# A change to a kernel

A Trainium2 kernel in raw Bass. Each change is traced through the code before it is run; then its result is given, and at the end why.

## The inputs

From the reference program:

~~~python
D_MODEL = 2048
BATCH = 1
SEQ = 256
DEPTH = 1
CHUNK = 64
HG_HEADS = 8
HG_DK = 128
HG_DV = 128
HG_WIDTH = HG_HEADS * HG_DV
AT_HEADS = 16
AT_DH = 64
AT_WIDTH = AT_HEADS * AT_DH
LEFT_CHUNKS = 8
BAND = (LEFT_CHUNKS + 1) * CHUNK
REL_CLIP = 256
N_REL = 2 * REL_CLIP + 1
D_FF = 4 * D_MODEL
N_BRANCH = 2
EPS = 1e-6
D_IN = 4 * HG_WIDTH + 3 * AT_WIDTH + N_BRANCH * D_MODEL
SPLIT_POINTS = (HG_WIDTH, 2 * HG_WIDTH, 3 * HG_WIDTH, 4 * HG_WIDTH,
                4 * HG_WIDTH + AT_WIDTH, 4 * HG_WIDTH + 2 * AT_WIDTH, 4 * HG_WIDTH + 3 * AT_WIDTH)
GRID_W = 64
GM_GROUPS = 8
GM_HEAD = 128
GM_WIDTH = GM_GROUPS * GM_HEAD
CHUNK_2 = 128
NA_HEADS = 16
NA_HEAD_DIM = 64
NA_WIDTH = NA_HEADS * NA_HEAD_DIM
NA_KR = 8
NA_KC = 16
IN_COLS = 2 * GM_WIDTH + 3 * NA_WIDTH + N_BRANCH * D_MODEL
D_FF_2 = 5504
CONV_W = 3
RMS_EPS = 1e-6
LN_EPS = 1e-5
NEG_INF = -1e30
_drawn_inputs = setup_inputs
def setup_inputs(seed=0):
    out = dict(first_inputs(seed))
    for name, value in second_inputs(seed + 1).items():
        if name != "x":
            out[name + "_2"] = value
    return out
def setup_inputs(seed=0):
    import zlib
    import numpy as np
    out = dict(_drawn_inputs(seed))
    spreads = {}
    factors = {'hg_norm_w': 6.794,
     'rel_bias': 5.947,
     'norm_mix_w': 4.459,
     'gm_ln_b_2': 8.0,
     'conv_b_2': 8.0,
     'norm_mlp_w': 8.0}
    for name, (base, spread) in spreads.items():
        noise = np.random.default_rng([zlib.crc32(name.encode()), seed]).standard_normal(out[name].shape)
        drawn = base * np.exp(spread * noise) if base else spread * noise
        out[name] = __import__('jax').numpy.asarray(drawn.astype(out[name].dtype))
    for name, factor in factors.items():
        out[name] = (out[name] * factor).astype(out[name].dtype)
    return out
~~~

## The kernel

This version passes the check below. Parts that the changes do not touch are left out, as marked.

~~~python
from contextlib import ExitStack
import concourse.bass as bass
import numpy as np
from concourse import mybir
F32 = mybir.dt.float32
F32R = mybir.dt.float32r
BF16 = mybir.dt.bfloat16
ALU = mybir.AluOpType
ACT = mybir.ActivationFunctionType
AX_X = mybir.AxisListType.X
ds = bass.ds
P = 128
T = 256
NT = T // P
D = 2048
KD = D // P
HEADS = 8
WIDTH = HEADS * P
# ... lines 19 to 30 left out
SLOTS = 5
LEAD = 4
# ... lines 33 to 38 stand in the diff
class Phase:
    def __init__(self, name, before, iters, blocks, tiles, crosses, shapes=None):
        self.name, self.iters, self.blocks, self.tiles, self.crosses = name, iters, blocks, tiles, crosses
# ... lines 42 to 50 left out
    def block(self, i, b):
        return self.base + self.blocks * i + b
    def tile(self, i, t):
        return self.tbase + self.tiles * i + t
    def cross(self, i, c):
        return self.cbase + self.crosses * i + c
    def slot(self, i, b):
        return self.block(i, b) % SLOTS
# ... lines 59 to 61 left out
        kt, cols = self.shapes.get(b, (KB, P))
# ... lines 63 to 66 left out
    def __init__(self, kind, group, t, value=0, half=0):
        self.kind, self.group, self.t, self.value, self.half = kind, group, t, value, half
# ... lines 69 to 87 left out
FFN = ffn_steps()
# ... lines 89 to 92 left out
def down_units(step):
    nk = FF2 % KB if step.group < 0 else KB
# ... lines 95 to 107 stand in the diff
    out, before = {}, None
    for name, iters, blocks, tiles, crosses, shapes in plan:
        before = out[name] = Phase(name, before, iters, blocks, tiles, crosses, shapes)
    return out
class Link:
    def __init__(self, eng, sem):
        self.eng, self.sem, self.k = eng, sem, 0
    def __call__(self, ins):
        self.k += 1
        ins.then_inc(self.sem, 1)
# ... lines 118 to 121 left out
):
    ph = phases()
    last_phase = ph["ffn2last"]
    with ExitStack() as ctx:
        def sb(name, shape, dt=F32):
            return ctx.enter_context(nc.sbuf_tensor(name, shape, dt))
        def psum(name):
            return ctx.enter_context(nc.psum_tensor(name, [P, 512], F32))
        def sem(name):
            return ctx.enter_context(nc.semaphore(name))
        w_raw = [sb(f"w_raw{s}", [P, BLOCK]) for s in range(SLOTS)]
        w_hi = [sb(f"w_hi{s}", [P, BLOCK], F32R) for s in range(SLOTS)]
        w_lo = [sb(f"w_lo{s}", [P, BLOCK], F32R) for s in range(SLOTS)]
        hT = sb("hT", [P, KD, T])
        XU = sb("XU", [P, KD, 2 * T], F32R)
        XY = sb("XY", [P, KD, 2 * T], F32R)
        G = sb("G", [P, 2 * KD, T])
        Gf = G[:, :, :].rearrange("p a t -> p (a t)")
        U = G[:, 0:KD, :]
        squares = G[:, KD:2 * KD, :]
        masks = sb("masks", [P, 2 * LEVELS + 1, P], BF16)
        ident = sb("ident", [P, P])
        ones = sb("ones", [P, P])
        cols = sb("cols", [P, P])
        convc = sb("convc", [P, 4, 2 * FF2])
        small = sb("small", [P, 64])
        HS = sb("HS", [P, 4, 4, P])
        work = sb("work", [P, 9, T + 2])
        cross = sb("cross", [P, 2, T])
        rs = sb("rs", [P, T])
# ... lines 152 to 162 left out
        acc = [psum("acc0"), psum("acc1")]
        acc_first = psum("acc_first")
        psE, psA, psT, psS, psX = (psum(n) for n in ("psE", "psA", "psT", "psS", "psX"))
        C_MIX1, C_MLP1, C_FIN1, C_MIX2, C_FFN2, C_FIN2, C_LB, C_LNG, C_LNB = 0, 16, 32, 48, 64, 80, 96, 112, 120
# ... lines 167 to 169 left out
        mix_rs, mix_ln = small[:, 24:27], small[:, 28:31]
        tok_r1, tok_ln, tok_ms, tok_rs = (small[:, 40 + 2 * n:42 + 2 * n] for n in range(4))
# ... lines 172 to 174 left out
        def head_value(kind, i):
            if i == HEADS - 1:
                return (v_nat, av_nat)[kind][:, :, :]
            return G[:, KD + 2 * i + kind, :].rearrange("p (a n) -> p a n", a=NT)
        def near_value(i):
# ... lines 180 to 187 stand in the diff
            return work[:, n, 0:T]
        KQ = HS[:, 0, :, :].rearrange("p a t -> p (a t)")
# ... lines 190 to 194 left out
        def score_columns(a, x):
            near = P if x == 1 else T
# ... lines 197 to 201 left out
        four_banks = [acc[0], acc[1], psT, psX]
# ... lines 203 to 212 left out
        def token_part(a, c):
            return Gf[:, a * D + c * CHUNK:a * D + (c + 1) * CHUNK]
        def on_last_chunk(name, step):
# ... lines 216 to 226 stand in the diff
            return (i * 2 + group) * KB + (0 if name.startswith("ffn1") else FF2 % KB)
        def ring_half(group, n):
            return group % 2 * KB + n
        landed = [sem(f"landed{s}") for s in range(SLOTS)]
        hi_done, lo_ready, w_used = sem("hi_done"), sem("lo_ready"), sem("w_used")
        acc_free, cross_ready = sem("acc_free"), sem("cross_ready")
# ... lines 233 to 241 left out
        def S(name):
            if name not in names:
                names[name] = sem(name)
            return names[name]
        TILE_CREDIT = 2
        block = ctx.enter_context(nc.Block())
        @block.sync
        def _(sp):
# ... lines 250 to 258 left out
            def load_x(q):
                sp.dma_start(hT[:, 2 * q:2 * q + 2, :], x_t[:, 2 * q:2 * q + 2, :]).then_inc(x_in[q], 16)
            def side(name, i, b):
                if name == "heads1" and b == 4:
                    offset = i * (2 * N_REL) + 1
                    sp.wait_ge(S("scores_read1"), i * 2)
                    sp.dma_start(bias[:, :, :], bass.AP(tensor=rel_bias.tensor, offset=offset,
                                                        ap=[[1, P], [N_REL, 2], [1, NREL_COLS]])).then_inc(S("bias1_in"), 16)
                if name == "ffn1last" and b == 0:
                    sp.dma_start(HS[:, 0:2, :, :].rearrange("p a b c -> p (a b c)"), w_s_t).then_inc(S("ws_in"), 16)
                    sp.dma_start(HS[:, 2:4, :, :].rearrange("p a b c -> p (a b c)"),
                                 bass.AP(tensor=mix_bias.tensor, offset=0, ap=[[0, P], [1, WIDTH]])).then_inc(S("bs_in"), 16)
                    sp.dma_start(kTop[:, 0:64], window).then_inc(S("bs_in"), 16)
                    sp.wait_ge(S("mz_ready1"), KD)
                    sp.dma_start(Gf[:, 0:2 * WIDTH],
                                 bass.AP(tensor=norm_rows.tensor, offset=0, ap=[[0, P], [1, 2 * WIDTH]])).then_inc(S("bs_in"), 16)
                if name == "ffn2first" and b == 0:
                    sp.wait_ge(S("mz_ready2"), KD)
                    sp.dma_start(final_row, bass.AP(tensor=norm_rows.tensor, offset=2 * WIDTH, ap=[[0, P], [1, D]])).then_inc(S("bs_in"), 16)
                if name == "heads2" and b == 4:
                    offset = i * (2 * RPB_R * RPB_C) + RPB_BACK
                    sp.wait_ge(S("scores_read2"), i * 2)
# ... lines 281 to 303 left out
        def _(pe):
            def products(p, i, b, bank, X, k0, first, last, nk=KB, col=0, width=P, operand=None, ks=None, used=1):
                s = p.slot(i, b)
                hi = w_hi[s][:, 0:nk * width].rearrange("p (k n) -> p k n", k=nk)
                lo = w_lo[s][:, 0:nk * width].rearrange("p (k n) -> p k n", k=nk)
                ks = range(nk) if ks is None else ks
                if col == 0 and ks[0] == 0:
                    pe.wait_ge(lo_ready, p.block(i, b) - RAW + 1)
                def high(k):
                    return nc.tensor.matmul(bank[:, :], hi[:, k, col:col + P], X[:, k0 + k, :],
                                            start=first and k == 0, stop=last and k == nk - 1 and k % 2 == 1,
                                            skip_group_check=True)
                def low(k):
                    return nc.tensor.matmul(bank[:, 0:T], lo[:, k, col:col + P], X[:, k0 + k, 0:T],
                                            start=False, stop=last and k == nk - 1 and k % 2 == 0, skip_group_check=True)
                for k in ks:
                    if operand is not None:
                        pe.wait_ge(*operand(k0 + k))
                    if k % 2 == 0:
                        high(k)
                        done = low(k)
                    else:
                        low(k)
                        done = high(k)
                if col + P == width and used:
                    done.then_inc(w_used, used)
            def value_products(p, b, X, banks, ready, turn=False):
# ... lines 331 to 335 left out
                for k in range(2):
                    pe.wait_ge(*ready(k0 + k))
                    if turn:
                        pe.wait_ge(S("x_turned"), (k0 + k) // 4 + 1)
                    for a in range(NT):
                        bank, first, last = banks[a], k0 + k == 0, k0 + k == KD - 1
                        x_hi, x_lo = (X[:, k0 + k, T * n + a * P:T * n + (a + 1) * P] for n in range(2))
                        if a and turn:
                            x_hi, x_lo = XY[:, k0 + k, 0:P], XY[:, k0 + k, P:T]
                        nc.tensor.matmul(bank[:, :], x_hi, hi[:, k, :], start=first, stop=False, skip_group_check=True)
# ... lines 346 to 351 stand in the diff
                    pe.wait_ge(u_ready, 2 * b + k + 1)
                    for a in range(NT):
                        done = nc.tensor.matmul(banks[a][:, :], U[:, 2 * b + k, a * P:(a + 1) * P],
                                                w_raw[b][:, k * CHUNK:(k + 1) * CHUNK],
                                                start=b + k == 0, stop=False, skip_group_check=True)
                done.then_inc(w_used, 1)
            def token_sums(n, col):
                for a in range(NT):
                    done = nc.tensor.matmul(psT[:, col + a:col + a + 1], sqacc[:, n, a * P:(a + 1) * P], ones[:, 0:1],
                                            start=True, stop=True)
                return done
            def one_by_one(s, base):
                return lambda k: (s, base + k + 1)
            def bank_free(p, i, t):
                pe.wait_ge(acc_free, p.tile(i, t) - 1 + TILE_CREDIT)
# ... lines 367 to 370 left out
            for b in range(p.blocks):
# ... lines 372 to 378 left out
                if b == 9:
                    pe.wait_ge(S("sq_first"), 2)
                    token_sums(0, 0)
                    nc.tensor.matmul(psT[:, NT:NT + 1], sqacc[:, 1, 0:P], ones[:, 0:1], start=True, stop=True).then_inc(S("tok_sum"), 1)
# ... lines 383 to 396 stand in the diff
                def job(i):
                    pe.wait_ge(S("kq_ready"), (LEVELS + 1) * i + n + 1)
# ... lines 399 to 401 left out
                    done = nc.tensor.matmul(bank[:, 0:P], HS[:, 3, 0, :], hs_view(P, [[2 * z, nb], [P + z, 2], [1, z]]), start=True, stop=True)
                    if n == 0:
                        for a in range(NT):
                            done = nc.tensor.matmul(bank[:, (a + 1) * P:(a + 2) * P], HS[:, 0, 3 * a, :], HS[:, 2, a, :],
# ... lines 406 to 460 left out
            after1 = {
# ... lines 462 to 470 left out
                16: [scan_out, prob_transposes(1)],
# ... lines 472 to 506 stand in the diff
                two = p.name.startswith("ffn2")
                back = 1 if p.name.endswith("first") and t < (2 if two else 4) else 2 if two else 3
                pe.wait_ge(acc_free, p.tile(i, t) - back + TILE_CREDIT)
            def ffn(name, i, X, A, ready, operand=None, sums=0):
                p, tile, waited = ph[name], 0, set()
# ... lines 512 to 574 left out
            def mix(i):
# ... lines 576 to 584 left out
                done.then_inc(S("mix_full"), 1)
            after2 = {
# ... lines 587 to 589 left out
                13: [attend(2)],
# ... lines 591 to 597 stand in the diff
            for i in range(ph["ffn2"].iters):
                ffn("ffn2", i, XU, XY, S("act2_ready"))
            ffn("ffn2last", 0, XU, XY, S("act2_ready"))
            last = [(b, s) for b, s in enumerate(FFN["ffn2last"]) if on_last_chunk("ffn2last", s)]
            for b, s in last:
                done = token_downs(last_phase, 0, b, s, XY, (0,), 0)
            done.then_inc(S("first_half"), 1)
# ... lines 605 to 607 left out
        def _(act):
# ... lines 609 to 612 left out
            def round_block(p, i, b):
                c = b + LEAD
                if p is last_phase and c >= p.blocks:
                    return
                s, n = p.slot(i, c), (p.size(c) if c < p.blocks else BLOCK)
                act.wait_ge(landed[s], p.landed(i, c))
                if p.block(i, c) >= RAW + SLOTS:
                    act.wait_ge(w_used, p.block(i, c) - SLOTS + 1)
                act.activation(w_hi[s][:, 0:n], w_raw[s][:, 0:n], ACT.Copy).then_inc(hi_done, 1)
            def copy_cross(p, i, c, b, bank):
                act.wait_ge(w_used, p.block(i, b) + 1)
                act.activation(cross[:, p.cross(i, c) % 2, :], bank[:, T:2 * T], ACT.Copy).then_inc(cross_ready, 1)
# ... lines 625 to 649 left out
            for b in range(p.blocks):
# ... lines 651 to 674 left out
                if b == 19:
                    act.wait_ge(S("masks_in"), 16)
                    act.activation(masks[:, :, :].rearrange("p a b -> p (a b)"), Gf[:, 0:(2 * LEVELS + 1) * P], ACT.Copy).then_inc(S("masks_set"), 1)
                if b in (15, 23, 31):
                    act.wait_ge(w_used, p.block(0, b) + 1)
                    for a in range(NT):
                        value_tile(b // 8, a)
            def round_next(p, i, b):
                if b + 1 < p.blocks:
                    round_block(p, i, b + 1)
                elif i + 1 < p.iters:
# ... lines 686 to 691 stand in the diff
            def softmax_exp(a, nk, x, i):
                act.wait_ge(S(f"max_ready{x}"), i * 2 + a + 1)
                for h in range(2):
                    ins = act.activation(probs[:, a, h, 0:nk], probs[:, a, h, 0:nk], ACT.Exp,
                                         bias=soft[:, 1, a, h:h + 1], accum_out=soft[:, 2, a, h:h + 1])
                    ins.then_inc(S(f"exp_done{x}"), 1)
            def evac_pT(h, x, i):
                n = 3 if x == 1 else 4
                act.wait_ge(S(f"pT_full{x}"), i * 2 + h + 1)
                if h == 0:
                    act.activation(pT[:, 0:n, :], psT[:, 0:n * P], ACT.Copy).then_inc(S(f"pT_ready{x}"), 1)
                else:
                    act.activation(wk(6), psX[:, 0:T], ACT.Copy).then_inc(S(f"pT_ready{x}"), 1)
                    act.activation(wk(7)[:, 0:(n - 2) * P], psX[:, T:n * P], ACT.Copy).then_inc(S(f"pT_ready{x}"), 1)
            def high_of_attention(x, i, X):
                act.wait_ge(S(f"attended{x}"), i + 1)
                act.activation(X[:, ds(i + HEADS, 1), 0:T], psS[:, 0:T].rearrange("p (a t) -> p a t", a=1),
                               ACT.Copy).then_inc(S(f"ybh_ready{x}"), 1)
            for i in range(p.iters):
                for b in range(p.blocks):
# ... lines 712 to 719 stand in the diff
                    if b and b % 2 == 0 and b not in (14, 16):
# ... lines 721 to 742 left out
                    if b == 17:
# ... lines 744 to 746 left out
                        act.activation(wk(5), wk(5), ACT.Exp, scale=-0.5).then_inc(S("o_rstd"), 1)
                        act.wait_ge(S("ya_z1"), i + 1)
# ... lines 749 to 784 stand in the diff
                operand_tile(KD + j, XY, j, fm2[:, j:j + 1], p, 0, j)
                if j:
                    act.wait_ge(sq2_added, j)
                act.activation(sqb[:, 1, :], hT[:, j, :], ACT.Square,
                               scale=cols[:, C_FIN1 + j:C_FIN1 + j + 1]).then_inc(sq2_ready, 1)
# ... lines 790 to 833 left out
            for b in range(p.blocks):
# ... lines 835 to 844 left out
                if b in (23, 31):
                    act.wait_ge(w_used, p.block(0, b) + 1)
                    for a in range(NT):
# ... lines 848 to 850 left out
                        ins.then_inc(S("av_out"), 1)
                if b in (7, 15):
                    act.wait_ge(S("tok_mean"), 2)
                    act.wait_ge(w_used, p.block(0, b) + 1)
                    for a in range(NT):
                        act.activation(values(a)[:, c * CHUNK:(c + 1) * CHUNK], val_banks[c][a][:, :], ACT.Gelu_apprx_tanh,
                                       scale=tok_rs[:, a:a + 1], accum_out=val_sum[:, 2 * c + a:2 * c + a + 1]).then_inc(S("gv_ready"), 1)
            p = ph["heads2"]
            round_block(p, 0, 0)
# ... lines 860 to 868 stand in the diff
                    if b == 6:
                        act.wait_ge(S("ya_z2"), i + 1)
                        act.activation(XU[:, ds(i, 1), 0:T], work[:, 1:2, 0:T], ACT.Copy).then_inc(S("yah_ready2"), 1)
# ... lines 872 to 877 left out
                        evac_pT(1, 2, i)
# ... lines 879 to 885 stand in the diff
                g = chunk_number("ffn2last", 0, FF2 // KB - 1, c)
# ... lines 887 to 940 left out
        def _(pool):
            def add_square(n):
                pool.wait_ge(sq_ready, n + 1)
                nc.gpsimd.tensor_tensor(sqacc[:, 0, :], sqacc[:, 0, :], sqb[:, 0, :], ALU.add).then_inc(sq_added, 1)
                pool.wait_ge(sq_added, n + 1)
# ... lines 946 to 951 left out
            def out_projection(name, n0):
# ... lines 953 to 960 stand in the diff
            pool.wait_ge(stat_done, 2)
            clear_sums()
            p = ph["ffn1last"]
            for b in range(p.blocks):
                add_square(KD + b)
                pool.wait_ge(sq2_ready, b + 1)
                nc.gpsimd.tensor_tensor(sqacc[:, 1, :], sqacc[:, 1, :], sqb[:, 1, :], ALU.add).then_inc(sq2_added, 1)
# ... lines 968 to 972 left out
        def _(dve):
            link = Link(dve, dve_step)
            V = nc.vector
            def mark(ins, s, value):
                ins.then_inc(s, 1)
                dve.wait_ge(s, value)
            def low_part(p, i, b):
                c = b + LEAD
                if p is last_phase and c >= p.blocks:
                    return
                s, n = p.slot(i, c), (p.size(c) if c < p.blocks else BLOCK)
                dve.wait_ge(hi_done, p.block(i, c) - RAW + 1)
                V.tensor_tensor(w_lo[s][:, 0:n], w_raw[s][:, 0:n], w_hi[s][:, 0:n].bitcast(F32),
                                ALU.subtract).then_inc(lo_ready, 1)
            def tile_sum(p, i, c, b, t, bank, dst):
                dve.wait_ge(cross_ready, p.cross(i, c) + 1)
                mark(V.tensor_tensor(dst, bank[:, 0:T], cross[:, p.cross(i, c) % 2, :], ALU.add), acc_free,
                     p.tile(i, t) + 1 + TILE_CREDIT)
# ... lines 991 to 1097 left out
            for i in range(p.iters):
                for b in range(p.blocks):
# ... lines 1100 to 1104 left out
                    if 0 <= n < LEVELS - 1:
                        next_spans(n)
# ... lines 1107 to 1113 stand in the diff
                        scaled_tile(p, i, 0, b, 0, bank, wk(0), S("hf_z"), i + 1)
                    if b == 2:
# ... lines 1116 to 1134 left out
                    if b == 14:
                        softmax_back(0, P, 1, i)
                        softmax_back(1, T, 1, i)
                        low_part(p, i, b)
# ... lines 1139 to 1153 stand in the diff
                    if b == 17:
                        low_of_attention(1, i, XY)
                        dve.wait_ge(S("o_rstd"), i + 1)
                        link(V.tensor_tensor(wk(0), wk(0), wk(5), ALU.mult))
                        mark(V.tensor_tensor(wk(0), wk(0), wk(3), ALU.mult), S("ya_z1"), i + 1)
# ... lines 1159 to 1183 stand in the diff
                link(V.tensor_tensor(h, bank[:, 0:T].rearrange("p (a t) -> p a t", a=1), h, ALU.add))
                mark(V.tensor_tensor(h, bank[:, T:2 * T].rearrange("p (a t) -> p a t", a=1), h, ALU.add), acc_free,
                     p.tile(i, t) + 1 + TILE_CREDIT)
            def low_operand(n, X, j, wcol):
# ... lines 1188 to 1205 stand in the diff
                for b, s in enumerate(FFN[name]):
                    low_part(p, i, b)
                    bank = ffn_bank(p, i, tile)
                    if s.kind == "up" and s.half:
                        tile_sum(p, i, c, b, tile, bank, wk(0))
                        link(V.tensor_tensor(wk(0), wk(0), rs[:, :], ALU.mult))
                        n, at = made(name, i, s.group) + s.t, ring_half(s.group, s.t)
# ... lines 1213 to 1267 left out
            p = ph["heads2"]
            for i in range(p.iters):
# ... lines 1270 to 1276 stand in the diff
                        scaled_tile(p, i, 1, b, 1, bank, wk(7), S("k_z2"), i + 1)
                    if b == 5:
                        scaled_tile(p, i, 2, b, 2, bank, wk(6), S("qk_ready2"), i + 1)
                    if b == 6:
# ... lines 1281 to 1290 left out
                        for h in range(2):
                            part = bias[:, h, :].rearrange("p (j k) -> p j k", k=64)
                            link(V.tensor_tensor(part, part, kTop[:, 0:64].rearrange("p (a k) -> p a k", a=1).to_broadcast([P, 6, 64]), ALU.add))
# ... lines 1294 to 1315 stand in the diff
                    link(V.memset(work[:, val, edge:edge + 1], 0.0))
            dve.wait_ge(rs_ready, 4)
# ... lines 1318 to 1374 left out
            for a in range(NT):
# ... lines 1376 to 1384 left out
                for part in (Gf[:, a * D:a * D + OUT_ACT], final_last[:, a * CHUNK:(a + 1) * CHUNK]):
                    V.tensor_scalar(part, part, small[:, 6 + a:7 + a], None, ALU.mult).then_inc(S("out_scaled0"), 1)
# ... lines 1387 to 1414 stand in the diff
        if step.kind == "up":
            return part(a["w_up"][0], step.half * BLOCK, KB, first + step.t * P)
        return part(a["w_down"][0], first, KB, step.t * P)
    first = 0 if step.group < 0 else (FF2 % KB) * P + (i * 2 + step.group) * BLOCK
# ... lines 1419 to 1465 left out
~~~

## The check

Each version is built for the chip and then run in the instruction-level simulator with its race detector on. The run must end, and the outputs must be finite and agree with the reference within bounds. A version can fail by a data race, a semaphore race, a deadlock, NaN or inf, wrong values, a read of memory that it has not written, or a refusal by the build. The simulator fills memory that was never written with NaN and refuses most reads of bytes that still belong to an earlier tile. The race detector takes semaphore waits and drains, with what follows from them, as order. Queue order serves between TensorE's matmuls and transposes, except in the row-tile case below; on another engine it does not order a compute instruction's write after an earlier compute instruction's read, whatever the distance. It also counts as data races, when nothing orders them, two engines on one PSUM bank and 32-partition quadrant, reads included; two matmuls from different row tiles of one tiling mode into one bank and quadrant; and two Pool instructions in which different Q7 cores both read or both write the same 16 partitions, the cores being counted from each operand's start partition. A wait on an engine's compute instruction covers its earlier compute instructions. Most reads of SBUF or PSUM bytes last written under another tensor's name are refused, padding included.

## Change 1, to the kernel above

~~~diff
--- before.py
+++ after.py
@@ -33,6 +33,9 @@
 RAW = 4
 KB = 8
 CHUNK = 512
+CHUNKS = D // CHUNK
+NEAR_TILES = {"heads1": 5, "heads2": 3}
+HEAD_CHUNK = 2 * P
 OUT_ACT = 3 * D // 8
 LAST_CHUNK = D // CHUNK - 1
 BLOCK = KB * P
@@ -95,13 +98,17 @@
     return [(u // nk, u % nk, nk) for u in (2 * step.t, 2 * step.t + 1)]
 def chunk_number(name, i, group, c):
     return (0 if group < 0 else i * 2 + group + 1) * (D // CHUNK) + c
+def out_order(i, b):
+    if i == 0 and b < 4:
+        return b % 2, b // 2
+    return b // 2, b % 2
 def phases():
-    plan = [("vals1", 1, 32, 0, 0, None), ("heads1", HEADS, 18, 9, 9, None), ("branch1", 2, 16, 16, 16, None), ("out1", 2, 16, 8, 0, None),
+    plan = [("vals1", 1, 32, 0, 0, None), ("heads1", HEADS, 18, 5, 5, None), ("branch1", CHUNKS, 2 * KB // 2, 0, 0, None), ("out1", 2, 16, 8, 0, None),
             ("ffn1first", 1, *ffn_counts("ffn1first"), None),
             ("ffn1", FF1 // KB // 2 - 1, *ffn_counts("ffn1"), None),
             ("ffn1last", 1, *ffn_counts("ffn1last"), None),
-            ("gmv", 1, 32, 0, 0, None), ("heads2", HEADS, 14, 7, 7, None),
-            ("branch2", 2, 16, 16, 16, None), ("out2", 2, 16, 8, 0, None),
+            ("gmv", 1, 32, 0, 0, None), ("heads2", HEADS, 14, 3, 3, None),
+            ("branch2", CHUNKS, 2 * KB // 2, 0, 0, None), ("out2", 2, 16, 8, 0, None),
             ("ffn2first", 1, *ffn_counts("ffn2first"), None),
             ("ffn2", FF2 // KB // 2, *ffn_counts("ffn2"), None),
             ("ffn2last", 1, *ffn_counts("ffn2last"), None)]
@@ -180,8 +187,8 @@
             if i < 5:
                 return G[:, (8, 9, 12, 16, 20)[i], :].rearrange("p (a n) -> p a n", a=NT)
             return (AT[:, 0:NT, :], v_nat[:, :, :], av_nat[:, :, :])[i - 5]
-        def head2_bank(i, t):
-            return acc[(7 * i + t) % 2]
+        def head_bank(t):
+            return acc[(t + 1) % 2]
         def values(a):
             return Gf[:, 24 * T + a * WIDTH:24 * T + (a + 1) * WIDTH]
         def wk(n):
@@ -216,11 +223,15 @@
             return name == "ffn2last" and down_units(step)[0][0] == LAST_CHUNK
         def complete(step):
             return step.kind == "up" and step.half == 1
-        def gate_of(i, b):
-            j, half = divmod(b, 2)
-            return i * 16 + (4 * (j // 2) + 2 * half + j % 2)
-        def mixed_before(b, blocks):
-            return [b // 2 - 1] if b and b % 2 == 0 else [b // 2] if b == blocks - 1 else []
+        gate_banks = [acc_first, acc[0]]
+        branch_banks = [[psT, psX], [acc[1], psA]]
+        turn_banks = [[acc[0], acc_first], [psE, psS]]
+        def head_gates(i, a):
+            return Gf[:, 4 * T * i + a * CHUNK:4 * T * i + (a + 1) * CHUNK]
+        def chunk_gates(c, a, kind):
+            return G[:, 8 * c + 2 * a + kind:8 * c + 2 * a + kind + 5:4, :]
+        def turn_tiles(c, n):
+            return turn_banks[c % 2][n][:, :].rearrange("p (a t) -> p a t", a=2)
         def made(name, i, group):
             if group < 0:
                 return 0
@@ -346,6 +357,19 @@
                         nc.tensor.matmul(bank[:, :], x_hi, lo[:, k, :], start=False, stop=False, skip_group_check=True)
                         done = nc.tensor.matmul(bank[:, :], x_lo, hi[:, k, :], start=False, stop=last, skip_group_check=True)
                 done.then_inc(w_used, 1)
+            def token_block(p, i, b, X, k0, banks, first, last):
+                s = p.slot(i, b)
+                hi = w_hi[s][:, :].rearrange("p (k n) -> p k n", k=2)
+                lo = w_lo[s][:, :].rearrange("p (k n) -> p k n", k=2)
+                pe.wait_ge(lo_ready, p.block(i, b) - RAW + 1)
+                for k in range(2):
+                    for a in range(NT):
+                        bank = banks[a]
+                        x_hi, x_lo = (X[:, k0 + k, T * n + a * P:T * n + (a + 1) * P] for n in range(2))
+                        nc.tensor.matmul(bank[:, :], x_hi, hi[:, k, :], start=first and k == 0, stop=False, skip_group_check=True)
+                        nc.tensor.matmul(bank[:, :], x_hi, lo[:, k, :], start=False, stop=False, skip_group_check=True)
+                        done = nc.tensor.matmul(bank[:, :], x_lo, hi[:, k, :], start=False, stop=last and k == 1, skip_group_check=True)
+                done.then_inc(w_used, 1)
             def raw_products(b, banks):
                 pe.wait_ge(landed[b], 16)
                 for k in range(2):
@@ -383,14 +407,26 @@
                     rms_sum()
                     pe.wait_ge(c_in, 16)
             p = ph["heads1"]
-            def in_tiles(p, i, X, after, bank_of):
+            def in_tiles(p, i, X, after):
+                near = NEAR_TILES[p.name]
                 for b in range(p.blocks):
                     t = b // 2
-                    if b % 2 == 0:
-                        bank_free(p, i, t)
+                    if t < near and b % 2 == 0:
+                        if t == 0:
+                            pe.wait_ge(acc_free, p.tile(i, 0) + TILE_CREDIT)
+                        else:
+                            bank_free(p, i, t)
+                        if t == 1:
+                            pe.wait_ge(S(f"gates_ready{p.name[-1]}"), NT * i)
                     if i == 0 and b in (0, 2):
                         pe.wait_ge(S("vals_out" if p.name == "heads1" else "av_out"), NT * (1 + 2 * (p.name == "heads1") + b // 2))
-                    products(p, i, b, bank_of(t), X, KB * (b % 2), b % 2 == 0, b % 2 == 1)
+                    if t < near:
+                        products(p, i, b, head_bank(t), X, KB * (b % 2), b % 2 == 0, b % 2 == 1)
+                    else:
+                        if t == near and b % 2 == 0:
+                            pe.wait_ge(acc_free, p.tile(i, near - 2) + 1 + TILE_CREDIT)
+                        k0 = 2 * (b - 2 * near)
+                        token_block(p, i, b, X, k0, gate_banks, k0 == 0, k0 == KD - 2)
                     for job in after.get(b, []):
                         job(i)
             def level_products(n):
@@ -472,35 +508,56 @@
                 17: [attend(1), scan_rms],
             }
             for i in range(p.iters):
-                in_tiles(p, i, XU, after1, lambda t: acc_first if t == 0 else acc[(t - 1) % 2])
+                in_tiles(p, i, XU, after1)
+            def turn_chunk(x, c):
+                pe.wait_ge(S(f"mixed{x}"), NT * (c + 1))
+                if c >= 2:
+                    pe.wait_ge(S(f"m_ready{x}"), 2 * (c - 1))
+                for n in range(2):
+                    bank = turn_banks[c % 2][n]
+                    for j in range(2):
+                        for a in range(NT):
+                            done = nc.tensor.transpose(bank[:, (2 * j + a) * P:(2 * j + a + 1) * P],
+                                                       G[:, 8 * c + 4 * n + 2 * a, j * P:(j + 1) * P], ident[:, :])
+                    done.then_inc(S(f"m_turned{x}"), 1)
             def branches(name):
+                p, x = ph[name], name[-1]
+                X = XY if name == "branch1" else XU
+                heads = ph["heads" + x]
+                pe.wait_ge(S(f"ya_ready{x}"), HEADS - 1)
+                for c in range(p.iters):
+                    for b in range(p.blocks):
+                        kind, k0 = b // 4, 2 * b
+                        if b % 4 == 0 and c:
+                            pe.wait_ge(S(f"branch_read{x}"), NT * (2 * c - 1 + kind))
+                        if c == 0 and b == 3:
+                            pe.wait_ge(S(f"ya_ready{x}"), HEADS)
+                        if c == 0 and b == 4:
+                            pe.wait_ge(S(f"yb_ready{x}"), HEADS)
+                            pe.wait_ge(acc_free, heads.tile(HEADS, 0) + TILE_CREDIT)
+                        token_block(p, c, b, X, k0, branch_banks[kind], b % 4 == 0, b % 4 == 3)
+                        if b == 2 and c:
+                            if c == 1:
+                                pe.wait_ge(S(f"gates_ready{x}"), NT * HEADS)
+                            turn_chunk(x, c - 1)
+            def out_projection(name):
                 p = ph[name]
-                X = XY if name == "branch1" else XU
-                x = name[-1]
+                X, x = XU if name == "out1" else XY, name[-1]
+                def mixed(k):
+                    return S(f"m_ready{x}"), k // 2 + 1
                 for i in range(p.iters):
                     for b in range(p.blocks):
-                        pe.wait_ge(acc_free, p.tile(i, b) - 3 + TILE_CREDIT)
-                        if b < 2:
-                            pe.wait_ge(acc_free, p.tbase - 1 + b + TILE_CREDIT)
+                        t, half = out_order(i, b)
+                        if half == 0:
+                            bank_free(p, i, t)
                         if i + b == 0:
-                            pe.wait_ge(S(f"ya_ready{x}"), HEADS - 1)
-                            products(p, i, b, four_banks[0], X, 0, True, True, ks=range(KB - 1), used=0)
-                        elif i == 0 and b == 1:
-                            pe.wait_ge(S(f"yb_ready{x}"), HEADS)
-                            products(p, i, b, four_banks[1], X, KB, True, True, used=0)
-                            pe.wait_ge(S(f"ya_ready{x}"), HEADS)
-                            products(p, i, 0, four_banks[0], X, 0, True, True, ks=(KB - 1,), used=2)
-                        else:
-                            products(p, i, b, four_banks[b % 4], X, KB * (b % 2), True, True)
-            def out_projection(name):
-                p = ph[name]
-                X = XU if name == "out1" else XY
-                for i in range(p.iters):
-                    for b in range(p.blocks):
-                        if b % 2 == 0:
-                            bank_free(p, i, b // 2)
-                        products(p, i, b, acc[b // 2 % 2], X, KB * (b % 2), b % 2 == 0, b % 2 == 1,
-                                 operand=one_by_one(S(f"m_ready{name[-1]}"), 0) if b < 2 else None)
+                            pe.wait_ge(S(f"m_ready{x}"), 2 * (CHUNKS - 1))
+                        if i == 0 and b == 1:
+                            pe.wait_ge(S(f"branch_read{x}"), NT * 2 * CHUNKS)
+                        products(p, i, b, acc[t % 2], X, KB * half, half == 0, half == 1,
+                                 operand=mixed if i == 0 and b in (0, 2) else None)
+                        if i == 0 and b == 1:
+                            turn_chunk(x, CHUNKS - 1)
             branches("branch1")
             out_projection("out1")
             def ffn_bank_free(p, i, t):
@@ -591,7 +648,7 @@
             }
             p = ph["heads2"]
             for i in range(p.iters):
-                in_tiles(p, i, XY, after2, lambda t: head2_bank(i, t))
+                in_tiles(p, i, XY, after2)
             branches("branch2")
             out_projection("out2")
             ffn("ffn2first", 0, XU, XY, S("act2_ready"), operand=one_by_one(x_ready, 2 * KD), sums=3 * KD)
@@ -686,6 +743,12 @@
                     round_block(p, i + 1, 0)
             p = ph["heads1"]
             round_block(p, 0, 0)
+            def sigmoid_gates(x, i):
+                p, scales = ph[f"heads{x}"], mix_rs if x == 1 else tok_rs
+                act.wait_ge(w_used, p.block(i, p.blocks - 1) + 1)
+                for a in range(NT):
+                    act.activation(head_gates(i, a), gate_banks[a][:, :], ACT.Sigmoid, scale=scales[:, a:a + 1])\
+                       .then_inc(S(f"gates_ready{x}"), 1)
             def sigmoid_of(n, wait_name, done_name, i):
                 act.wait_ge(S(wait_name), i + 1)
                 act.activation(wk(4), wk(n), ACT.Sigmoid).then_inc(S(done_name), 1)
@@ -712,8 +775,11 @@
                     t = b // 2
                     if b == 0:
                         round_next(p, i, b)
+                        if i:
+                            sigmoid_gates(1, i - 1)
                     if b % 2:
-                        copy_cross(p, i, t, b, acc_first if t == 0 else acc[(t - 1) % 2])
+                        if t < NEAR_TILES["heads1"]:
+                            copy_cross(p, i, t, b, head_bank(t))
                         round_next(p, i, b)
                     if b == 1:
                         sigmoid_of(0, "hf_z", "hf_sig", i)
@@ -749,36 +815,38 @@
                         act.activation(XY[:, ds(i, 1), 0:T], work[:, 0:1, 0:T], ACT.Copy).then_inc(S("yah_ready1"), 1)
             def free_cross(p, i, t):
                 act.wait_ge(acc_free, p.tile(i, t) - 1 + TILE_CREDIT)
+            def mixed_high(x, c, X):
+                for n in range(2):
+                    j = 4 * c + 2 * n
+                    act.wait_ge(S(f"m_turned{x}"), 2 * c + n + 1)
+                    act.activation(X[:, j:j + 2, 0:T], turn_tiles(c, n), ACT.Copy).then_inc(S(f"mh_ready{x}"), 1)
             def branches(name, X):
-                p, x = ph[name], name[-1]
-                act.wait_ge(S(f"gates_z{x}"), HEADS)
-                for i in range(p.iters):
+                p, x = ph[name], int(name[-1])
+                sigmoid_gates(x, HEADS - 1)
+                for c in range(p.iters):
                     for b in range(p.blocks):
-                        round_block(p, i, b)
-                        gate = G[:, ds(gate_of(i, b), 1), :]
-                        act.activation(gate, gate, ACT.Sigmoid).then_inc(S(f"gates_ready{x}"), 1)
-                        free_cross(p, i, b)
-                        copy_cross(p, i, b, b, four_banks[b % 4])
-                        for j in mixed_before(b, p.blocks):
-                            act.wait_ge(S(f"mz_ready{x}"), i * 8 + j + 1)
-                            act.activation(X[:, ds(i * 8 + j, 1), 0:T], work[:, 2 * (j % 2):2 * (j % 2) + 1, 0:T], ACT.Copy)\
-                               .then_inc(S(f"mh_ready{x}"), 1)
+                        round_block(p, c, b)
+                        if b == 3 and c:
+                            mixed_high(x, c - 1, X)
             def operand_tile(n, X, j, wcol, p, i, t):
                 act.wait_ge(acc_free, p.tile(i, t) + 1 + TILE_CREDIT)
                 act.wait_ge(sq_added, n)
                 act.activation(sqb[:, 0:1, :], hT[:, ds(j, 1), :], ACT.Square).then_inc(sq_ready, 1)
                 act.activation(X[:, ds(j, 1), 0:T], hT[:, ds(j, 1), :], ACT.Copy, scale=wcol).then_inc(uh_ready, 1)
-            def out_projection(name, X, n0, c0):
+            def out_projection(name, M, X, n0, c0):
                 p = ph[name]
                 for i in range(p.iters):
                     for b in range(p.blocks):
                         round_block(p, i, b)
-                        if b % 2:
-                            j = i * 8 + b // 2
-                            operand_tile(n0 * KD + j, X, j, cols[:, ds(j + c0, 1)], p, i, b // 2)
+                        t, half = out_order(i, b)
+                        if i == 0 and b == 1:
+                            mixed_high(name[-1], CHUNKS - 1, M)
+                        if half:
+                            j = i * 8 + t
+                            operand_tile(n0 * KD + j, X, j, cols[:, ds(j + c0, 1)], p, i, t)
             branches("branch1", XU)
             act.preload_act_table_set("natural_log_exp_and_others")
-            out_projection("out1", XY, 0, C_MLP1)
+            out_projection("out1", XU, XY, 0, C_MLP1)
             act.wait_ge(stat_done, 2)
             rstd(rs[:, :], psS[:, 0:T], D, eps_rms, rs1[:, :], rs_ready)
             def next_operand(p, j):
@@ -860,9 +928,11 @@
             for i in range(p.iters):
                 for b in range(p.blocks):
                     t = b // 2
-                    if b % 2:
-                        copy_cross(p, i, t, b, head2_bank(i, t))
+                    if b % 2 and t < NEAR_TILES["heads2"]:
+                        copy_cross(p, i, t, b, head_bank(t))
                     round_next(p, i, b)
+                    if b == 0 and i:
+                        sigmoid_gates(2, i - 1)
                     if b == 1:
                         act.wait_ge(S("u_z"), i + 1)
                         act.activation(wk(0), wk(0), ACT.Gelu_apprx_tanh).then_inc(S("u_ready"), 1)
@@ -879,7 +949,7 @@
                     if b == 13:
                         high_of_attention(2, i, XU)
             branches("branch2", XY)
-            out_projection("out2", XU, 2, C_FFN2)
+            out_projection("out2", XY, XU, 2, C_FFN2)
             act.wait_ge(stat_done, 5)
             rstd(rs[:, :], psS[:, 0:T], D, eps_rms, rs1[:, :], rs_ready)
             def final_squares(c, halves):
@@ -953,8 +1023,9 @@
                 p = ph[name]
                 for i in range(p.iters):
                     for b in range(p.blocks):
-                        if b % 2:
-                            add_square(i * 8 + (n0 * KD + b // 2))
+                        t, half = out_order(i, b)
+                        if half:
+                            add_square(i * 8 + (n0 * KD + t))
             pool.wait_ge(stat_done, 1)
             clear_sums()
             out_projection("out1", 0)
@@ -1107,7 +1178,7 @@
                     if 0 <= n + 1 < LEVELS:
                         widen_spans(n + 1, i)
                     t = b // 2
-                    bank = acc_first if t == 0 else acc[(t - 1) % 2]
+                    bank = head_bank(t)
                     if b == 1:
                         if i == 0:
                             dve.wait_ge(rs_ready, 1)
@@ -1139,15 +1210,6 @@
                     if b == 12:
                         softmax_front(0, P, 1, i)
                         softmax_front(1, T, 1, i)
-                    if b in (11, 13, 15, 17):
-                        n = (b - 11) // 2
-                        tile_sum(p, i, 5 + n, b, 5 + n, bank, wk(8))
-                        ins = V.tensor_tensor(G[:, ds(i * 4 + n, 1), :], work[:, 8:9, 0:T],
-                                              rs[:, :].rearrange("p (a t) -> p a t", a=1), ALU.mult)
-                        if n == 3:
-                            mark(ins, S("gates_z1"), i + 1)
-                        else:
-                            link(ins)
                     if b == 16:
                         dve.wait_ge(S("o_copied"), i + 1)
                         mark(V.tensor_tensor(wk(4), wk(0), wk(0), ALU.mult), S("o_sq"), i + 1)
@@ -1159,25 +1221,33 @@
                         dve.wait_ge(S("yah_ready1"), i + 1)
                         mark(V.tensor_tensor(XY[:, ds(i, 1), T:2 * T], work[:, 0:1, 0:T],
                                              XY[:, ds(i, 1), 0:T].bitcast(F32), ALU.subtract), S("ya_ready1"), i + 1)
+            def mixed_low(x, c, X):
+                for n in range(2):
+                    j = 4 * c + 2 * n
+                    dve.wait_ge(S(f"mh_ready{x}"), 2 * c + n + 1)
+                    mark(V.tensor_tensor(X[:, j:j + 2, T:2 * T], turn_tiles(c, n), X[:, j:j + 2, 0:T].bitcast(F32), ALU.subtract),
+                         S(f"m_ready{x}"), 2 * c + n + 1)
+            def gated(x, p, c, kind):
+                dve.wait_ge(w_used, p.block(c, 4 * kind + 3) + 1)
+                dve.wait_ge(S(f"gates_ready{x}"), 2 * NT * (c + 1))
+                for a in range(NT):
+                    gate = chunk_gates(c, a, kind)
+                    mark(V.tensor_tensor(gate, branch_banks[kind][a][:, :].rearrange("p (h n) -> p h n", h=2), gate, ALU.mult),
+                         S(f"branch_read{x}"), NT * (2 * c + kind) + a + 1)
             def branches(name, X):
                 p, x = ph[name], name[-1]
-                for i in range(p.iters):
+                for c in range(p.iters):
                     for b in range(p.blocks):
-                        low_part(p, i, b)
-                        j, half = divmod(b, 2)
-                        at = 2 * (j % 2)
-                        z = work[:, at + half:at + half + 1, 0:T]
-                        tile_sum(p, i, b, b, b, four_banks[b % 4], wk(at + half))
-                        gate = G[:, ds(gate_of(i, b), 1), :]
-                        dve.wait_ge(S(f"gates_ready{x}"), i * 16 + b + 1)
-                        link(V.tensor_tensor(z, z, gate, ALU.mult))
-                        if half:
-                            mark(V.tensor_tensor(wk(at), wk(at), wk(at + 1), ALU.add), S(f"mz_ready{x}"), i * 8 + j + 1)
-                        for j in mixed_before(b, p.blocks):
-                            dve.wait_ge(S(f"mh_ready{x}"), i * 8 + j + 1)
-                            mark(V.tensor_tensor(X[:, ds(i * 8 + j, 1), T:2 * T], work[:, 2 * (j % 2):2 * (j % 2) + 1, 0:T],
-                                                 X[:, ds(i * 8 + j, 1), 0:T].bitcast(F32), ALU.subtract),
-                                 S(f"m_ready{x}"), i * 8 + j + 1)
+                        low_part(p, c, b)
+                        if b == 3:
+                            gated(x, p, c, 0)
+                            if c:
+                                mixed_low(x, c - 1, X)
+                        if b == 7:
+                            gated(x, p, c, 1)
+                            for a in range(NT):
+                                m = chunk_gates(c, a, 0)
+                                mark(V.tensor_tensor(m, m, chunk_gates(c, a, 1), ALU.add), S(f"mixed{x}"), NT * c + a + 1)
             def add_to_residual(p, i, b, t, bank, j):
                 dve.wait_ge(w_used, p.block(i, b) + 1)
                 h = hT[:, ds(j, 1), :]
@@ -1188,18 +1258,21 @@
                 dve.wait_ge(uh_ready, n + 1)
                 mark(V.scalar_tensor_tensor(X[:, ds(j, 1), T:2 * T], hT[:, ds(j, 1), :], wcol,
                                             X[:, ds(j, 1), 0:T].bitcast(F32), ALU.mult, ALU.subtract), x_ready, n + 1)
-            def out_projection(name, X, n0, c0):
+            def out_projection(name, M, X, n0, c0):
                 p = ph[name]
                 for i in range(p.iters):
                     for b in range(p.blocks):
                         low_part(p, i, b)
-                        if b % 2:
-                            j = i * 8 + b // 2
-                            add_to_residual(p, i, b, b // 2, acc[b // 2 % 2], j)
+                        t, half = out_order(i, b)
+                        if i == 0 and b == 1:
+                            mixed_low(name[-1], CHUNKS - 1, M)
+                        if half:
+                            j = i * 8 + t
+                            add_to_residual(p, i, b, t, acc[t % 2], j)
                             low_operand(n0 * KD + j, X, j, cols[:, ds(j + c0, 1)])
+            branches("branch1", XU)
             link(V.tensor_tensor(fm2, cols[:, C_FIN1:C_FIN1 + KD], cols[:, C_MIX2:C_MIX2 + KD], ALU.mult))
-            branches("branch1", XU)
-            out_projection("out1", XY, 0, C_MLP1)
+            out_projection("out1", XU, XY, 0, C_MLP1)
             dve.wait_ge(rs_ready, 2)
             def ffn1(name, i):
                 p, tile, c = ph[name], 0, 0
@@ -1270,7 +1343,7 @@
                 for b in range(p.blocks):
                     low_part(p, i, b)
                     t = b // 2
-                    bank = head2_bank(i, t)
+                    bank = head_bank(t)
                     if b == 1:
                         scaled_tile(p, i, 0, b, 0, bank, wk(0), S("u_z"), i + 1)
                     if b == 3:
@@ -1294,22 +1367,13 @@
                     if b == 7:
                         softmax_front(0, T, 2, i)
                         softmax_front(1, T, 2, i)
-                    if b in (7, 9, 11, 13):
-                        n = (b - 7) // 2
-                        tile_sum(p, i, 3 + n, b, 3 + n, bank, wk(8))
-                        ins = V.tensor_tensor(G[:, ds(i * 4 + n, 1), :], work[:, 8:9, 0:T],
-                                              rs[:, :].rearrange("p (a t) -> p a t", a=1), ALU.mult)
-                        if n == 3:
-                            mark(ins, S("gates_z2"), i + 1)
-                        else:
-                            link(ins)
                     if b == 9:
                         softmax_back(0, T, 2, i)
                         softmax_back(1, T, 2, i)
                     if b == 13:
                         low_of_attention(2, i, XU)
             branches("branch2", XY)
-            out_projection("out2", XU, 2, C_FFN2)
+            out_projection("out2", XY, XU, 2, C_FFN2)
             dve.wait_ge(S("conv_in"), 16)
             for val in range(2):
                 for edge in (0, T + 1):
@@ -1387,28 +1451,33 @@
 def weight_block(a, name, i, b):
     def part(w, row, ntiles, col, ncols=P):
         return w[row:row + ntiles * P, col:col + ncols].reshape(ntiles, P, ncols).transpose(1, 0, 2)
+    def gates(w, row, col):
+        return np.concatenate([part(w, row, 2, col + n * D, HEAD_CHUNK) for n in range(2)], axis=2)
     half = b % 2
     if name == "heads1":
         t = b // 2
         starts = [1, 0, 3, 5, 4]
-        col = starts[t] * WIDTH + i * P if t < 5 else (7 * WIDTH + (t - 5) // 2 * D + (t - 5) % 2 * P + i * (2 * P))
-        return part(a["w_in"][0], half * BLOCK, KB, col)
+        if t >= len(starts):
+            return gates(a["w_in"][0], (b - 2 * len(starts)) * (2 * P), 7 * WIDTH + i * HEAD_CHUNK)
+        return part(a["w_in"][0], half * BLOCK, KB, starts[t] * WIDTH + i * P)
     if name == "vals1":
         c = b // (KD // 2)
         return part(a["w_in"][0], b % (KD // 2) * (2 * P), 2, (6, 2)[c % 2] * WIDTH + c // 2 * CHUNK, CHUNK)
     if name == "heads2":
         t = b // 2
         starts = [0, 3, 2]
-        col = starts[t] * WIDTH + i * P if t < 3 else (5 * WIDTH + (t - 3) // 2 * D + (t - 3) % 2 * P + i * (2 * P))
-        return part(a["w_in_2"][0], half * BLOCK, KB, col)
+        if t >= len(starts):
+            return gates(a["w_in_2"][0], (b - 2 * len(starts)) * (2 * P), 5 * WIDTH + i * HEAD_CHUNK)
+        return part(a["w_in_2"][0], half * BLOCK, KB, starts[t] * WIDTH + i * P)
     if name == "gmv":
         return part(a["w_in_2"][0], b % (KD // 2) * (2 * P), 2, (1, 4)[b // KD] * WIDTH + b % KD // (KD // 2) * CHUNK, CHUNK)
     if name == "branch1":
-        return part((a["w_branch_a"], a["w_branch_b"])[half][0], 0, KB, i * (8 * P) + b // 2 * P)
+        return part((a["w_branch_a"], a["w_branch_b"])[b // 4][0], b % 4 * (2 * P), 2, i * CHUNK, CHUNK)
     if name == "branch2":
-        return part(a["w_branch_2"][0], half * BLOCK, KB, i * (8 * P) + b // 2 * P)
+        return part(a["w_branch_2"][0], b * (2 * P), 2, i * CHUNK, CHUNK)
     if name in ("out1", "out2"):
-        return part((a["w_out"] if name == "out1" else a["w_out_2"])[0], half * BLOCK, KB, i * (8 * P) + b // 2 * P)
+        t, half = out_order(i, b)
+        return part((a["w_out"] if name == "out1" else a["w_out_2"])[0], half * BLOCK, KB, i * (8 * P) + t * P)
     step = FFN[name][b]
     if name.startswith("ffn1"):
         first = (i * 2 + step.group) * BLOCK
~~~

### Trace

1. The diff in order.
 - Constants: CHUNKS=4, NEAR_TILES 5 and 3, HEAD_CHUNK=256.
 - `out_order` permutes the first four blocks of out1/out2 trip 0. `phases` cuts heads tiles/crosses to 5 and 3; branch becomes 4 trips of 8 blocks with no tiles.
 - `head_bank(t)=acc[(t+1)%2]`. New `gate_banks`, `branch_banks`, `turn_banks` and views of G.
 - PE: `token_block`, `in_tiles`, `turn_chunk`, `branches`, `out_projection`.
 - ACT: `sigmoid_gates`, `mixed_high`, `branches`, `out_projection`.
 - Pool: `out_order` in the square loop.
 - DVE: gate tiles removed, `mixed_low`, `gated`, `branches`, `out_projection`.
 - Host: `weight_block` reorders columns.

2. Weight blocks. Heads1 has 18 blocks: 10 near, 8 gate. A gate block is rows `(b-10)*256`, two K tiles, 256 columns of gate A and 256 of gate B, so [128, 2, 512], 1024 columns = BLOCK. `token_block` views a slot as k=2, n=512, which agrees. Heads2: 6 near, 8 gate, 14 blocks. Branch1: b//4 picks the matrix, b%4*256 the row (1024 rows each), i*512 the column. Branch2: b*256 over 2048 rows. X row `k0=2*b` for b=0..7 gives 0..15; y_a occupies 0..7 and y_b 8..15. Totals: branch 32 blocks, as the old 2·16. The shapes close.

3. Gate layout. Head i writes `Gf[:, 1024*i + a*512 : +512]`, which is G rows 4i+2a (gate A, 256 columns) and 4i+2a+1 (gate B). Chunk c covers columns 512c..512c+511, heads 2c and 2c+1. `chunk_gates(c,a,kind)` takes rows 8c+2a+kind and +4: stop is +5, step 4, two rows. That is heads 2c and 2c+1. The matching output view is `(h n)` with h=2, n=256. Correct. The last stop is 24+2+1+5=32, within 32 rows.
 The old write was also G rows 4i..4i+3 at head i, so the bytes that other tenants must have vacated are the same. The question is when they are vacated: the write for head i now falls in trip i+1, b=0, later than before. `head_value` for i<7 sits at rows 16+2i and 16+2i+1. Head 4 writes rows 16..19, held by heads 0 and 1; head 6 writes 24..27 (heads 4 and 5); head 7 writes 28..31 (head 6 and row 30,31 unused). All earlier heads' values. heads2's attention values in G are at rows 8,9,12,16,20: head 2 writes 8..11 where heads 0 and 1 sat, head 3 writes 12..15 (head 2), head 4 writes 16..19 (head 3), head 5 writes 20..23 (head 4). Each is read by an earlier head.

4. Ordering of that write on ACT against PE's reads of those values. `sigmoid_gates(1, i-1)` waits `w_used >= block(i-1,17)+1`. PE executes in order, so the last block of trip i-1 follows its jobs up to b=16; `attend(1)` of trip i-1 runs after b=17. Head i-1's values do not lie in rows 4(i-1)..4(i-1)+3 for any i-1 except where 16+2h lies in 4h..4h+3, h=7 or 8; head 7 uses v_nat. Closed. In heads2, head h against rows 4h..4h+3: 8,9 vs 0..7; 12 vs 8..11; 16 vs 12..15; 20 vs 16..19. Closed.

5. PSUM banks. Gate banks are acc_first and acc[0]; `head_bank` uses acc[1], acc[0], acc[1], acc[0], acc[1] for t=0..4. PE enters the gates at t=5 after `acc_free >= tile(i,3)+1+2`: tile 3 drained from acc[0]. For heads2 near-2=1: tile 1 drained from acc[0]. Tile 2 still in acc[1]. Good.
 Next trip: t=0 into acc[1] waits `acc_free >= tile(i,0)+2`. Tile(i,0) counts all earlier tiles as tile index; increments total tile+1+2 after tile tile, so this means all tiles before (i,0) drained. Good. t=1 into acc[0] waits `gates_ready >= NT*i`: both sigmoids of trips 0..i-1. acc_first is rewritten at gates of trip i, after that. Good. t=1 also waits `bank_free` tile(i,1)-1+2, tile(i,1)-2 drained. Could gates_ready wait deadlock? ACT's sigmoid at trip i b=0 follows `round_next(p,i,0)`, depends only on w_used of trip i-1. Good. For t=2 into acc[1], bank_free requires tile(i,0) drained.

6. i=0 first: vals_out waits at b 0 and 2. heads1 values used acc, etc.; the waits `vals_out` NT*3 at b=0 and NT*4 at b=2 existed. Did their bank mapping fit the new head_bank? Previously heads1 t=0 was acc_first, t=1 acc[0], t=2 acc[1]. Now t=0 is acc[1], t=1 acc[0], under NT*3=6 at b=0 and 8 at b=2. vals1 evacuates four groups of two banks; the last pair is freed only at 8. If the last pair contained acc[1], the t=0 matmul would overwrite it under 6. The value bank assignment is among the omitted lines. In the old code t=0 took acc_first under 6, and t=1 at b=2 took acc[0] under 8, so the old lines give no protection to acc[1] at 6. The last group, c=3, may use either pair; ACT's `b in (15,23,31)` uses `value_tile(b // 8, a)`. The printed lines leave this open.

7. For heads2, i=0 waits are av_out ≥ 2 at b=0 and 4 at b=2. Old `head2_bank(0,0)=acc[0]` under 2 and acc[1] at t=1 under 4. New t=0 is acc[1] under 2. ACT increments av_out at b=23 and 31, each a pair. If the first pair were (acc[0], acc[1]), both orders close; if the pairs split otherwise, old t=0 on acc[0] tells that acc[0] is free at 2. A pair by token halves containing acc[0] most naturally holds acc[1].

8. Branch start. branch_banks: psT, psX for kind 0; acc[1], psA for kind 1. `ya_ready >= 7` precedes writing psT and psX. Last reader of psT/psX: `evac_pT` of head 7 by ACT, at trip 7. PE's own order: `attend` at b=17 (heads1) and b=13 (heads2) consumes pT and therefore waits for evac's `pT_ready`, an ACT increment. PE passes attend before branches, so psT and psX are drained of pT. scan_rms at b=17 goes to a bank in hidden lines; its reader must be done before ya_ready 8. The old code wrote the first branch tile to psT and the second to psX at exactly the same gate (`ya_ready>=7` then yb_ready before psX). New psX is written under ya_ready 7 alone; old psX came after `yb_ready >= HEADS`. What reads psX late? evac_pT h=1 reads psX, drained before attend. scan_rms's bank is read by ACT around b=17 (`o_rstd`), in lines not printed; old psT was safe under 7, and psX or psA stays unseen.

9. psA: written at b==4 after `yb_ready >= 8` and `acc_free >= heads.tile(8,0)+2`, all heads tiles drained, freeing acc[1]. By b=3, `ya_ready>=8` covers the DVE chain behind `o_rstd`. For heads2, `ya_ready2 ≥ 8` covers DVE's reads of psA. DVE completion is reported in order, so psA readers on DVE are covered; ACT readers precede ya.

10. Chunk cycle. `gated(c,0)` waits `w_used` of block (c,3) and `gates_ready >= 4(c+1)`, heads 2c and 2c+1, so 16 at c=3: `sigmoid_gates(x,7)` runs at the start of ACT's branches. Marks `branch_read` to 4c+1, 4c+2, then kind 1 to 4c+4. PE at c, kind 0 waits 2(2c-1)=4c-2... for c=1: 2, meaning kind 0 of chunk 0 read; kind 1 waits 4c = 4: chunk 0 entirely. Correct.

11. Turn. At c≥1, b=2, PE waits `mixed >= 2c` for chunk c-1. DVE reaches that after b=7 of trip c-1; `low_part` at DVE for (c, …) is LEAD=4 ahead, so lo for (c,0..3) was written at b=4..7 of c-1. PE needs (c,2) before the turn; already made. No cycle. turn_banks[0]=acc[0], acc_first: gated by gates_ready 16 at c==1 — sigmoid of head 7 read. turn_banks[1]=psE, psS. psS holds attention output, read by high/low_of_attention: yb_ready 8 covers. psE readers precede. Chunk c≥2 (argument) waits `m_ready >= 2(c-1)`: c=2 needs 2, chunk 0 done. c=3 needs 4, chunk 1. Good. transposes: source rows 8c+4n+2a, columns j*128: mixed values in kind 0 rows; output [feature, token] at (2j+a)*128 gives j tiles × 256 tokens, matches `p (a t)` a=2, X rows 4c+2n, +1. Correct.

12. ACT `mixed_high` at b==3 waits m_turned 2(c-1)+n+1; PE's turn follows block (c,2), whose hi rounding came earlier. ACT writes XU rows in branch1 (X of branch1 is XY, so no clash); DVE waits mh_ready and subtracts. mixed_low follows gated(c,0), which needs w_used (c,3), no dependence back. XU's earlier readers are heads1 matmuls, all finished before ya/mixed.

13. Final chunk. PE out1, b=0: t0 half0, waits m_ready 6. bank acc[0], used as turn bank for chunk 2 (even). m_ready 6 means chunk 2 subtracted: drained. Operands K rows 0..7 need m_ready up to 4. b=1 is (1,0), bank acc[1], after branch_read 16. Then turn chunk 3 into psE, psS. b=2 is (0,1): `operand=mixed` up to 8. b=3 (1,1) follows. `bank_free` for b=0: tile(0,0)-1+2=tbase+1, met.
 Slot progress: DVE at out b=1 calls low_part(b=1) then mixed_low(3), needing mh_ready 8, needing the turn, needing `products` (0,1), whose lo came at branch trip 3. ACT the same. No deadlock. Then `half` is 0 for b=0,1; b=2 → t 0, b=3 → t 1. X=XY output in `operand_tile` writes rows j of XY; y operands read before. stats: psS is turn bank 1; rms sums in psS follow ACT/DVE reads: PE's `sq` sums come after out1 and stat order. Old psS unused in branch; Pool ordering n0*KD+t stays 0,1,2. 

14. fm2's DVE write moves after `branches`; its storage is on an unprinted line, its printed reader is ffn1last. No hazard appears.
 rs scaling was replaced by `mix_rs`, `tok_rs`, `[128,1]` scales per token, correct for token-major tiles. mix_rs spans small[:,24:27] and tok_rs columns 46:48; tok_rs is already read by gelu. mix_rs[:, 0:2] would be token rstd, with a third column for NT:NT+1.

15. Forecast. The dependences printed close. The riskiest access is the first head tile into acc[1] under the earlier `vals_out` count, whose deciding evacuation lines are hidden; the second is psX under ya_ready 7. The narrowest closed access is the turn into acc[0], held by `gates_ready` 16 and released by `m_ready` 6. A pass is expected; if it fails, a bank race at a phase seam is the likely form.

Verdict before the run: it passes the check (chance of passing: 66 in 100).

### Result

The version deadlocked.

~~~text
DeadlockException: Deadlock detected!
simulate(): machine quiescent with 10 timeline(s) still parked — deadlock:
  Core 0: SP is stuck at I-1037 (DMACopy, kernel.py:284): mz_ready1 (Sem137) is 0 and must be >= 16. Nothing found on this core adds to it.
  Core 0: ACT is stuck at I-20656 (EventSemaphore, just before kernel.py:678): landed1 (Sem101) is 1536 and must be >= 1552. SP I-1039 (DMACopy, kernel.py:268) would add 16, but comes 1 instruction after I-1037, where SP is stuck; 96 more instructions would add to it.
  Core 0: PL is stuck at I-23240 (TensorTensor, kernel.py:1014): sq_ready (Sem123) is 16 and must be >= 17. ACT I-20677 (Activation, kernel.py:834) would add 1, but comes 14 instructions after I-20656, where ACT is stuck; 31 more instructions would add to it.
  Core 0: DVE is stuck at I-27048 (TensorTensor, kernel.py:1056): hi_done (Sem105) is 477 and must be >= 478. ACT I-20657 (Activation, kernel.py:678) would add 1, but comes 1 instruction after I-20656, where ACT is stuck; 480 more instructions would add to it.
  Core 0: PE is stuck at I-10494 (EventSemaphore, just before kernel.py:324): act1_ready (Sem169) is 63 and must be >= 64. DVE I-27057 (TensorTensor, k
~~~

## Trying a fix

SP is parked in `side` for `ffn1last`, at `sp.wait_ge(S("mz_ready1"), KD)`: the count is 0, 16 is needed, and nothing found adds to it. The only printed increment stood in DVE's old `branches`, in `mark(..., S(f"mz_ready{x}"), ...)`, which the change deleted. SP therefore never reaches I-1039, which would raise `landed1` from 1536 to 1552, so ACT stops, and with it DVE on `hi_done` and Pool on `sq_ready`. PE lacks `act1_ready` 64; its line is cut. The wait protected `Gf[:, 0:2 * WIDTH]` from being overwritten. In the new code G's last branch use is `turn_chunk`, after `mixed`. DVE's `m_ready`, fed through `m_turned` and `mh_ready`, ends at 2 * CHUNKS = 8 and follows every such use. `ffn2first` has the same dead wait on `mz_ready2`.

~~~diff
--- before.py
+++ after.py
@@ -281,9 +281,9 @@
                                  bass.AP(tensor=mix_bias.tensor, offset=0, ap=[[0, P], [1, WIDTH]])).then_inc(S("bs_in"), 16)
                     sp.dma_start(kTop[:, 0:64], window).then_inc(S("bs_in"), 16)
-                    sp.wait_ge(S("mz_ready1"), KD)
+                    sp.wait_ge(S("m_ready1"), 2 * CHUNKS)
                     sp.dma_start(Gf[:, 0:2 * WIDTH],
                                  bass.AP(tensor=norm_rows.tensor, offset=0, ap=[[0, P], [1, 2 * WIDTH]])).then_inc(S("bs_in"), 16)
                 if name == "ffn2first" and b == 0:
-                    sp.wait_ge(S("mz_ready2"), KD)
+                    sp.wait_ge(S("m_ready2"), 2 * CHUNKS)
                     sp.dma_start(final_row, bass.AP(tensor=norm_rows.tensor, offset=2 * WIDTH, ap=[[0, P], [1, D]])).then_inc(S("bs_in"), 16)
                 if name == "heads2" and b == 4:
~~~

Four chunks with two marks each bring `m_ready` to exactly 8 early in the output projection, long before SP's few blocks of lead reach either side load, so both waits can end. They also order the loads after the transposes and the gate products. What remains is the second half, which the deadlock hid: bank seams into `heads2` and `branch2`, the unprinted place of `final_row`, and any left-out wait on a deleted name. Chance of passing: 77 in 100.

The patched version passed the check.

The run confirms that both waits can end and that the race detector finds nothing at the seams into `heads2` and `branch2`; the patched version was not run on a chip. The patch cures the fault and gives up no part of the change. The second hunk was not tested alone. `m_turned` at 8 would already follow the last printed branch read of G; `m_ready` adds only the last chunk's `mixed_high` and `mixed_low`. No other printed place needs mending.

## Why change 1 failed

The rule comes from the code and the message: a wait for a count above 0 needs an increment that some engine can reach, `S(name)` creates the semaphore on demand, and the build accepts a wait whose producer is gone. Before the change DVE's `mark` in `branches` ordered the load over G after the last gate product. A chip would hang too: the Trainium skill's page on debugging hangs names unsatisfiable semaphore waits as a cause.

The trace in hindsight. No step visited `side`. Step 1 logged the DVE hunk as "`gated`, `branches`" and never listed the semaphores that its removed lines incremented. Step 13 says "No deadlock" after checking only PE, ACT and DVE at the out-projection seam, without asking whether every remaining wait still had a producer.

The printed kernel holds both consumers, and searching the diff for `mz_ready` shows two deleted lines, the ACT wait and the DVE `mark`, and no added one. Among the printed lines neither wait in `side` then has a producer, and the message says that nothing found on the core adds to `mz_ready1`, so no left-out line does either.

Step 15's "dependences printed close" is therefore false. Step 8 also misread the old code: with `four_banks = [acc[0], acc[1], psT, psX]` the first two branch tiles went to acc[0] and acc[1], and psT and psX were first written at b=2 and b=3, after the waits for `yb_ready` and `ya_ready` at `HEADS`, so the old code did not show psT to be safe under 7. Step 5 left out a wait: before ACT reaches `sigmoid_gates` at b=0 of trip i, its `round_next(p, i, 0)` rounds block (i,5) and so needs `w_used` of block (i,0) too, not only of trip i-1. That closes no cycle, because PE runs block (i,0) before it waits for `gates_ready` at b=2. The bank seams it feared, acc[1] under the `vals_out` wait and psX under `ya_ready` 7, are unaltered in the patched version, and that version passed the race detector.

To carry over. When a change deletes an instruction that increments a named semaphore, search every engine's program, the DMA queue's included, for remaining waits on that name, since the build accepts a wait whose producer is gone.
